# A change to a kernel

A Trainium2 kernel in raw Bass. Each change is traced through the code before it is run; then its result is given, and at the end why.

## The inputs

From the reference program:

~~~python
D_MODEL = 1024
BATCH = 1
SEQ = 256
DEPTH = 1
BLOCK = 128
EPS = 1e-6
MLA_HEADS = 8
MLA_NOPE = 64
MLA_ROPE = 32
MLA_V = 64
MLA_KV_RANK = 256
ROPE_THETA = 10000.0
DIL_PATTERNS = ((128, 1), (512, 4), (2048, 16))
N_DIL_GROUPS = 3
DIL_HEADS = 8
DIL_HEAD_DIM = 64
N_EXPERT_GROUPS = 4
EXPERTS_PER_GROUP = 8
N_EXPERTS = N_EXPERT_GROUPS * EXPERTS_PER_GROUP
TOP_K_EXPERT = 2
D_FF_EXPERT = 256
MLA_Q_COLS = MLA_HEADS * (MLA_NOPE + MLA_ROPE)
DIL_COLS = 3 * N_DIL_GROUPS * DIL_HEADS * DIL_HEAD_DIM
GATE_COLS = 2 * D_MODEL
IN_COLS = MLA_Q_COLS + MLA_KV_RANK + MLA_ROPE + DIL_COLS + GATE_COLS
DEPTH_2 = 2
HEAD_DIM = 128
MOBA_HEADS = 4
RET_HEADS = 4
MOBA_BLOCK = 256
MOBA_TOPK = 3
MOBA_QCHUNK = 32
RET_CHUNK = 128
CONV_WIDTH = 3
PEER_HEADS = 8
PEER_NKEYS = 128
PEER_NEXPERTS = PEER_NKEYS * PEER_NKEYS
PEER_TOPK = 16
PEER_DKEY = 256
PEER_TOKCHUNK = 128
N_EVEN = (DEPTH_2 + 1) // 2
N_ODD = DEPTH_2 // 2
MOBA_W = MOBA_HEADS * HEAD_DIM
RET_W = RET_HEADS * HEAD_DIM
def setup_inputs(seed=0):
    out = dict(first_inputs(seed))
    for name, value in second_inputs(seed + 1).items():
        if name != "x":
            out[name + "_2"] = value
    return out
def setup_inputs(seed=0):
    import zlib
    import numpy as np
    out = dict(_drawn_inputs(seed))
    spreads = {}
    factors = {'b_gate': 8.0,
     'q_norm_mla': 5.386,
     'k_norm_mla': 4.509,
     'q_norm_dil': 8.0,
     'b_router_group': 24.736,
     'b_router_expert': 3.621,
     'norm_ffn_2': 5.43,
     'final_norm_2': 8.004}
    for name, (base, spread) in spreads.items():
        noise = np.random.default_rng([zlib.crc32(name.encode()), seed]).standard_normal(out[name].shape)
        drawn = base * np.exp(spread * noise) if base else spread * noise
        out[name] = jnp.asarray(drawn.astype(out[name].dtype))
    for name, factor in factors.items():
        out[name] = (out[name] * factor).astype(out[name].dtype)
    return out
~~~

## The kernel

This version passes the check below. Parts that the changes do not touch are left out, as marked.

~~~python
from contextlib import ExitStack
import numpy as np
import concourse.bass as bass
from concourse import mybir
P = 128
F32 = mybir.dt.float32
I32 = mybir.dt.int32
U32 = mybir.dt.uint32
ALU = mybir.AluOpType
ACT = mybir.ActivationFunctionType
X = mybir.AxisListType.X
EPS = 1e-6
NEG = -1e30
T = 256
D = 1024
NSLOT = 6
NB = 9
NDIAG = 6
AHEAD = 5
MORE = 53
AR = 28672
ARENA = AR + 2184
H = 64
NX = 13
NMORE = 10
NTILE = 16
NOVER = 4
NT = NTILE + NOVER
NONE = 4095.0
IN_COLS = (0, 512) + tuple(1056 + 512 * j for j in range(13))
class Signal:
    def __init__(self, sem):
        self.sem, self.n, self.now, self.plan = sem, 0, {}, None
    def up(self, *names, by=1):
        self.n += by
        for name in names:
            self.now[name] = self.n
        return by
    def mark(self, name):
        self.now[name] = self.n
    def at(self, name):
        return self.now.get(name, 1) if self.plan is None else self.plan[name]
    def restart(self):
        self.plan, self.now, self.n = self.now, {}, 0
class Table:
    def __init__(self, missing):
        self.missing, self.now, self.plan = missing, {}, None
    def __setitem__(self, name, value):
        self.now[name] = value
    def __getitem__(self, name):
        return self.now.get(name, self.missing) if self.plan is None else self.plan[name]
    def all_of(self, name):
        return (self.now if self.plan is None else self.plan).get(name, ())
    def restart(self):
        self.plan, self.now = self.now, {}
class Counting:
    def __getattr__(self, name):
        return self
    def __call__(self, *args, **kw):
        return self
    def __enter__(self):
        return self
    def __exit__(self, *args):
        return None
    def __gt__(self, other):
        return self
def build(nc, a, out):
    ctx = ExitStack()
    with ctx:
        def sb(name, shape, dt=F32):
            return ctx.enter_context(nc.sbuf_tensor(name, shape, dt))
        signals, tables = [], []
        def signal(name):
            signals.append(Signal(ctx.enter_context(nc.semaphore(name))))
            return signals[-1]
        def table(missing):
            tables.append(Table(missing))
            return tables[-1]
        pe, ve, ac, po = signal("s_pe_done"), signal("s_dve_done"), signal("s_act_done"), signal("s_pool_done")
        landed = [signal(f"s_slot_landed{i}") for i in range(NSLOT + NX)]
        got = {}
        def fetched(name):
            if name not in got:
                got[name] = signal("s_got_" + name)
            return got[name]
        slot_of, spent = table(0), table((pe.sem, 1))
        emptied = table((ve.sem, 1))
        x = sb("x", [P, 2, D])
        xn = sb("xn", [P, 2, D])
        hT = sb("hT", [P, 8, T])
        ring = sb("ring", [P, NSLOT, 2048])
# ... lines 92 to 114 left out
        class Rings:
            def __init__(self):
                self.restart()
            def restart(self):
                self.bank, self.held, self.owner = 0, set(), [None] * 8
                self.slot, self.tile, self.slots = 0, [None] * (NSLOT + NX), range(NSLOT)
# ... lines 121 to 132 left out
            def next_slot(self, name, place=None):
                s = place
                if place is None:
# ... lines 136 to 207 left out
        def load(e, name, src, place=None):
            s, before = rings.next_slot(name, place)
            if before is not None:
                e.wait_ge(*spent[before])
            e.dma_start(place_of(s)[:, 0:src.shape[1]], src).then_inc(landed[s].sem, landed[s].up(name, by=16))
        def place_of(s):
            if s < NSLOT:
                return ring[:, s, :]
            return kept_tile if s == NSLOT else arena[:, 2048 * (s - NSLOT):2048 * (s - NSLOT + 1)]
# ... lines 217 to 225 left out
        def load_tiles(e, name, w, at_, c0, n, kn=8):
            for i, (k, m) in enumerate(parts(n, kn)):
                load(e, (name, c0, k), w[at_ + i])
        def product_part(e, name, c0, n, lhs, k, m, kn):
# ... lines 230 to 235 left out
            for c in range(2):
                b = bank_of[(name, c0, c)]
                before = bank_before[(name, c0, c)]
                if k == 0 and before is not None:
# ... lines 240 to 257 left out
        def chunk_product(e, kind, c0, c, k):
            name, s = (kind, c0, c), slot_of[(kind, c0, k)]
            if k == 0:
                _, before = rings.take(name, hold=True)
                if before is not None:
# ... lines 263 to 273 left out
        def turn(e, name, blocks):
            b, before = rings.take(name)
            if before is not None:
# ... lines 277 to 281 left out
        def pe_idle_work(e, name, n, cols):
            b, before = rings.take(("idle", name))
            if before is not None:
# ... lines 285 to 336 left out
        def sp_residual(e, n, w):
            for c0 in (0, 512):
                for k in (0, 4):
                    load(e, ("res" + n, c0, k), w[c0 // 256 + k // 4])
        def pe_residual(e, n, lhs, second, mid0, mid1, ready):
            def half(c, c0):
                name = ("res" + n, c0, "c", c)
                b, before = rings.take(name, hold=True)
                if before is not None:
# ... lines 346 to 391 left out
        def act_residual(e, n, mid0, mid1, free):
            e.wait_ge(ve.sem, ve.at(("res" + n, 512, "c", 0)))
            free(e)
# ... lines 395 to 424 left out
        def pe_pairs(e, tag, jobs, among):
            E, PT = E_of[tag], PT_of[tag]
            n_ = len(jobs) // 2
            def scores(i):
# ... lines 429 to 431 left out
                for at_, (b, h, g, col) in enumerate(plan):
                    name, part = (tag, "s", i, b), jobs[2 * i + h]["parts"][g]
                    if b not in seen:
                        seen.add(b)
                        _, before = rings.take(name)
                        if before is not None:
# ... lines 438 to 450 left out
            def values(i):
                c, k, m = jobs[2 * i]["c"], i % 4, blocks_of(jobs[2 * i])
                name = (tag, "o", c)
                if k == 0:
                    _, before = rings.take(name, hold=True)
                    if before is not None:
# ... lines 457 to 571 left out
        def sp_fill_step(e, c0, half):
            if c0 >= 5664 and half == 0:
                lo = c0 - 5664
                load(e, ("bias", c0), row(b_gate[lo:lo + 512], 512))
            load(e, ("in", c0, 4 * half), w_in[IN_AT[c0] + half])
# ... lines 577 to 633 left out
        def tensor_first(e):
# ... lines 635 to 691 left out
            for c in range(2):
                e.wait_ge(ve.sem, ve.at(("dil", "OT", c)))
                for c0 in (0, 512):
                    name, s = ("o_dil", c0, c), slot_of[("o_dil", c0, 0)]
                    _, before = rings.take(name)
                    if before is not None:
# ... lines 698 to 973 left out
        at = [0]
# ... lines 975 to 1003 left out
        homes = [ring[:, i, :] for i in range(NSLOT)] + [more[:, i, :] for i in range(NMORE)]
        homes += [xflat, hT[:, :, :].rearrange("p k t -> p (k t)"), gain[:, :, :].rearrange("p c n -> p (c n)")]
        XN_AT, HT_AT, GAIN_AT = [NSLOT + NMORE + i for i in range(3)]
        h_rows = nc.dram_tensor("h_rows", [T, D], F32).ap()
        y_rows = nc.dram_tensor("y_rows", [2 * T, D], F32).ap()
        xg_in = [signal(f"s_xg_landed{i}") for i in range(3)]
        ys_out = [signal(f"s_ys_stored{i}") for i in range(2)]
        xg_in2 = [signal(f"s_xg2_landed{i}") for i in range(3)]
        ys_out2 = [signal(f"s_ys2_stored{i}") for i in range(2)]
# ... lines 1013 to 1016 left out
        def sp_expert(e, n, h, part, second):
            name = ("x", n, h, part)
            s, before = rings.next_slot(name)
            if before is not None:
                e.wait_ge(*spent[before])
            elif s in (XN_AT, HT_AT):
                e.wait_ge(fetched("h_rows").sem, fetched("h_rows").at("all"))
                e.wait_ge(pe.sem, pe.at(("lg", 1)))
            elif s == GAIN_AT:
                e.wait_ge(ve.sem, ve.at(("xn", "ffn", 1)))
            elif s in (NSLOT + 1, NSLOT + 2):
# ... lines 1028 to 1033 left out
            elif isinstance(e, Counting):
# ... lines 1035 to 1053 left out
        def pe_tiles(e, lo, hi, came, also):
# ... lines 1055 to 1067 left out
            def up(n):
# ... lines 1069 to 1071 left out
                if before is not None:
# ... lines 1073 to 1085 left out
            def down(n):
                e.wait_ge(ac.sem, ac.at(("heT", n)))
                wt = weights(n, 2, 2)
                for hf in range(2):
                    b, before = rings.take(("down", n, hf))
                    if before is not None:
# ... lines 1092 to 1199 left out
        def sync_moe(e):
            sp_residual(e, "ffn", a["c_w_out"])
            r = rings.slot % NSLOT
            more_at = [NSLOT + i for i in range(NMORE)]
            rings.rotate(more_at[:1] + more_at[3:] + [(r + i) % NSLOT for i in range(2)] + more_at[1:3]
                         + [(r + i) % NSLOT for i in range(2, 6)] + [GAIN_AT, HT_AT, XN_AT])
            sp_tiles(e, 0, NTILE)
            over_branch(e, count_over(e), landed, lambda: sp_tiles(e, NTILE, NT))
            rings.narrow(NSLOT)
        def tensor_moe(e):
# ... lines 1210 to 1215 left out
            def router(e, c):
                b, before = rings.take(("lg", c), hold=True)
                if before is not None:
# ... lines 1219 to 1236 left out
            def bank(name):
                b, before = rings.take(name)
                if before is not None:
# ... lines 1240 to 1517 left out
            over_branch(e, count_over(e), [po], body)
            for c in range(2):
                pool_norm(e, "mix0", c)
        W1 = arena[:, 14336:17920]
        TAIL = 25811
        V0 = arena[:, TAIL:TAIL + 1024]
        K0 = arena[:, TAIL + 1024:TAIL + 2048]
        dec1 = arena[:, TAIL + 2048:TAIL + 3072].rearrange("p (h n) -> p h n", h=4)
        tab = arena[:, TAIL + 3072:TAIL + 3328].rearrange("p (s c n) -> p s c n", s=2, c=2)
        MO = arena[:, TAIL + 3328:TAIL + 4608]
        dec0 = arena[:, 1024:1536].rearrange("p (h n) -> p h n", h=4)
        dec = (dec0, dec1)
        C1 = arena[:, 19968:22016]
        tmp2 = C1
        RT = (arena[:, 23040:23552].rearrange("p (h n) -> p h n", h=4), W1[:, 0:1024].rearrange("p (h n) -> p h n", h=4))
        E2 = (MO[:, 0:512].rearrange("p (h n) -> p h n", h=4), MO[:, 0:1024].rearrange("p (h n) -> p h n", h=4))
        PT2 = (MO[:, 512:1024].rearrange("p (j n) -> p j n", j=4), W1[:, 1536:2560].rearrange("p (j n) -> p j n", j=8))
        junk = MO[:, 0:512]
        cat = xn
        catT = (hT[:, :, 0:P], hT[:, :, P:2 * P])
        w_e, w_e_out = a["c_even_w_in"], a["c_even_w_out"]
        KIND = (0, 512, 1536, 2048)
        AGAIN = (0, 512, 1536, 2048)
        AT0 = {0: 18432, 512: 18944, 1024: TAIL, 1536: 22016, 2048: 22528, 2560: TAIL + 512, 3072: 19456}
        RET = {0: [(0, 1, 2, 3)], 1: [(0, 1), (2, 3)]}
        def part2(c, lo, n):
            if c:
                return W1[:, lo:lo + n]
            at_ = AT0[lo - lo % 512] + lo % 512
            return arena[:, at_:at_ + n]
        def kind2(kind, c):
            if c:
                v = C1[:, 512 * kind:512 * kind + 512]
            elif kind % 2:
                v = K0[:, 256 * (kind - 1):256 * (kind - 1) + 512]
            else:
                v = arena[:, 256 * kind:256 * kind + 512]
            return v.rearrange("p (h t) -> p h t", h=4)
        def even_tile(c, c0, k):
            return ("again", c0, k) if c and c0 in AGAIN else ("even", c0, k)
        def join_tile(c, c0, k):
            return ("join again", c0, k) if c else ("join", c0, k)
        def sync_even(e):
            def bring(c, c0, k, place):
                load(e, even_tile(c, c0, k), w_e[c0 // 256 + k // 4], place)
            def bring_join(c, c0, k, place):
                load(e, join_tile(c, c0, k), w_e_out[c0 // 256 + k // 4], place)
            bring(0, 0, 0, 0)
            for c in range(2):
                e.wait_ge(fetched(f"yb{c}").sem, fetched(f"yb{c}").at("all"))
            for i, (c0, k) in enumerate([(0, 4), (512, 0), (512, 4), (1536, 0), (1536, 4)]):
                bring(0, c0, k, 1 + i)
            past(e, "moe", pe)
            e.wait_ge(po.sem, po.at("over"))
            for s in ys_out:
                e.wait_ge(s.sem, s.at("all"))
            bring(0, 2048, 0, NSLOT + 5)
            bring(0, 2048, 4, NSLOT + 6)
            bring_join(0, 0, 0, NSLOT + 3)
            bring_join(0, 512, 0, NSLOT + 4)
            e.wait_ge(ve.sem, ve.at(("x", "mix0", 1)))
            bring_join(0, 0, 4, NSLOT + 1)
            bring_join(0, 512, 4, NSLOT + 2)
            for i, c0 in enumerate((1024, 2560, 3072)):
                for k in (0, 4):
                    bring(0, c0, k, 2 * i + k // 4)
            bring(1, 0, 0, NSLOT + 5)
            bring(1, 0, 4, NSLOT + 6)
            load(e, ("wq", 0, 0), a["c_w_q"][0, 0], NSLOT + 3)
            load(e, ("wq", 0, 1), a["c_w_q"][0, 1], NSLOT + 4)
            bring(1, 512, 0, NSLOT + 1)
            bring(1, 512, 4, NSLOT + 2)
            bring(1, 1536, 0, NSLOT + 5)
            bring(1, 1536, 4, NSLOT + 6)
            bring(1, 2048, 0, NSLOT + 3)
            bring(1, 2048, 4, NSLOT + 4)
        def pe_even_in(e, c, c0, k):
            name, t = ("even", c0, c), even_tile(c, c0, k)
            if k == 0:
                _, before = rings.take(name, hold=True)
                if before is not None:
                    e.wait_ge(*emptied[before])
            wt = tile(e, t, 4)
            for i in range(4):
                r = e.matmul(banks[:, bank_of[name], :], hT[:, k + i, c * P:(c + 1) * P], wt[:, i, :],
                             start=(k + i == 0), stop=(k + i == 7))
            r.then_inc(pe.sem, pe.up(name))
            used(t)
            if k == 4:
                rings.drop(name)
        def pe_turn_kind(e, c, kind):
            lo = KIND[kind]
            e.wait_ge(ve.sem, ve.at(("rope2", 0 if lo < 1024 else 1536, c)))
            turn(e, ("k2", kind, c), [part2(c, lo + i * P, P) for i in range(4)])
        def pe_moba_scores(e, c, g):
            w_ = P * (c + 1)
            b, before = rings.take(("ms", c, g))
            if before is not None:
                e.wait_ge(*emptied[before])
            for kind in (0, 1):
                e.wait_ge(ac.sem, ac.at(("k2", kind, c)))
            for i, h in enumerate(RET[c][g]):
                for kc in range(c + 1):
                    r = e.matmul(banks[:, b, w_ * i + P * kc:w_ * i + P * (kc + 1)], kind2(0, c)[:, h, :],
                                 kind2(1, kc)[:, h, :], start=True, stop=True)
            r.then_inc(pe.sem, pe.up(("ms", c, g)))
        def pe_moba_turn(e, c, g):
            for h in RET[c][g]:
                e.wait_ge(ac.sem, ac.at(("exp2", c, h)))
            turn(e, ("mT", c, g), [E2[c][:, h, P * kc:P * (kc + 1)] for h in RET[c][g] for kc in range(c + 1)])
        def pe_moba_values(e, c, g):
            name = ("moba", "o", c)
            if g == 0:
                _, before = rings.take(name, hold=True)
                if before is not None:
                    e.wait_ge(*emptied[before])
                for kc in range(c + 1):
                    e.wait_ge(ac.sem, ac.at(("even", 1024, kc)))
            e.wait_ge(ac.sem, ac.at(("mT", c, g)))
            for h in RET[c][g]:
                for kc in range(c + 1):
                    r = e.matmul(banks[:, bank_of[name], P * h:P * (h + 1)], PT2[c][:, (c + 1) * h + kc, :],
                                 part2(kc, 1024 + P * h, P), start=(kc == 0), stop=(kc == c))
            r.then_inc(pe.sem, pe.up(name))
            if g == len(RET[c]) - 1:
                rings.drop(name)
        def pe_ret_scores(e, c, g):
            w_ = P * (c + 1)
            b, before = rings.take(("rs", c, g))
            if before is not None:
                e.wait_ge(*emptied[before])
            for kind in (2, 3):
                e.wait_ge(ac.sem, ac.at(("k2", kind, c)))
            for i, h in enumerate(RET[c][g]):
                for kc in range(c + 1):
                    r = e.matmul(banks[:, b, w_ * i + P * kc:w_ * i + P * (kc + 1)],
                                 kind2(3, kc)[:, h, :], kind2(2, c)[:, h, :], start=True, stop=True)
            r.then_inc(pe.sem, pe.up(("rs", c, g)))
        def pe_ret_values(e, c):
            b, before = rings.take(("ro", c))
            if before is not None:
# ... lines 1659 to 1667 left out
            r.then_inc(pe.sem, pe.up(("ro", c)))
        def pe_turn_cat(e, c, k):
            e.wait_ge(ve.sem, ve.at(("moba", "o", c) if k == 0 else ("cat", c)))
            turn(e, ("cat", c, k), [cat[:, c, P * (k + i):P * (k + i + 1)] for i in range(4)])
        def pe_join(e, c, c0, k):
            name, t = ("joined", c, c0), join_tile(c, c0, k)
            if k == 0:
                _, before = rings.take(name, hold=True)
                if before is not None:
                    e.wait_ge(*emptied[before])
            wt = tile(e, t, 4)
            e.wait_ge(ac.sem, ac.at(("cat", c, k)))
# ... lines 1680 to 1758 left out
        def dve_moba_joined(e, c):
# ... lines 1760 to 1765 left out
            e.tensor_tensor(cat[:, c, 0:512].rearrange("p (h n) -> p h n", h=4),
# ... lines 1767 to 1780 left out
        def dve_gated(e, c):
            cv = cat[:, c, 512:1024]
            e.wait_ge(ac.sem, ac.at(("even", 3072, c)))
            chain(e, ve)
            e.tensor_tensor(cv, banks[:, bank_of[("ro", c)], :], part2(c, 3072, 512), ALU.mult).then_inc(ve.sem, ve.up())
            emptied[("ro", c)] = (ve.sem, ve.n)
        def dve_cat(e, c):
            cv3 = cat[:, c, 512:1024].rearrange("p (h n) -> p h n", h=4)
            e.wait_ge(po.sem, po.at(("rms", c)))
            chain(e, ve)
            e.tensor_tensor(cv3, cv3, ssq[:, c, 0:4].unsqueeze(2).to_broadcast([P, 4, P]),
                            ALU.mult).then_inc(ve.sem, ve.up(("cat", c)))
# ... lines 1793 to 1850 left out
        def act_turned_cat(e, c, k):
            act_unload(e, ("cat", c, k), catT[c][:, k:k + 4, :], turned(("cat", c, k), P, 4))
        def scalar_even(e):
            act_turned_chunk(e, "mix0", 1)
            past(e, "moe", pe, ve, po)
            decay = a["c_decay"]
            for name, dst, src in (("tab", tab, a["c_rope2"]), ("dec0", dec0, decay[:, :, 0:P]),
                                   ("dec1", dec1, decay[:, :, P:3 * P])):
                g = fetched(name)
                e.dma_start(dst, src).then_inc(g.sem, g.up("all", by=16))
            gain_fetch(e, "ffn20")
            gain_fetch(e, "mix1")
            g = fetched("kt0")
            e.dma_start(kt, a["c_keys"][0]).then_inc(g.sem, g.up("all", by=16))
            g = fetched("conv")
            e.dma_start(cw, a["c_conv"]).then_inc(g.sem, g.up("all", by=16))
            for c0 in (0, 512, 1536):
                act_even_out(e, 0, c0)
            act_turned_kind(e, 0, 0)
            act_turned_kind(e, 0, 1)
            act_even_out(e, 0, 2048)
            act_moba_exp(e, 0, 0)
            act_even_out(e, 0, 1024)
            act_moba_turned(e, 0, 0)
            act_turned_kind(e, 0, 2)
            act_turned_kind(e, 0, 3)
            act_even_out(e, 0, 2560)
            act_turned_cat(e, 0, 0)
            e.wait_ge(ve.sem, ve.at(("rope2", 1536, 0)))
            e.wait_ge(pe.sem, pe.at(("ro", 0)))
            e.activation(tmp2[:, 0:512], banks[:, bank_of[("ro", 0)], :], ACT.Square).then_inc(ac.sem, ac.up(("rsq", 0)))
            act_even_out(e, 0, 3072)
            act_turned_cat(e, 0, 4)
            e.wait_ge(ve.sem, ve.at(("joined", 0, 512)))
            act_square(e, "ffn20", 0)
            act_turned_chunk(e, "ffn20", 0)
            act_score(e, 0, 0, (0,))
            act_key_score(e, 0, 0, (0,))
            act_score(e, 0, 1, (0,))
            act_key_score(e, 0, 1, (0,))
            act_even_out(e, 1, 0)
            act_texp(e, 0, 0, 0)
            act_even_out(e, 1, 512)
        def gpsimd_even(e):
            pool_rsqrt(e, ssq[:, 0, 0:4], ("rms", 0))
            pool_norm(e, "ffn20", 0)
        at[0] = 0
        rows = place(NB * 2 * D).rearrange("p (i d) -> p i d", i=NB)
        qp = [place(512) for _ in range(2)]
        sc0 = [place(256) for _ in range(2)]
        sc1 = [place(256) for _ in range(8)]
        cand = place(256)
        eq = place(256)
        diag = place(NDIAG * P).rearrange("p (i n) -> p i n", i=NDIAG)
        vals = place(32).rearrange("p (j n) -> p j n", j=2)
        ti = place(32).rearrange("p (j n) -> p j n", j=2)
        iu = place(32).bitcast(U32).rearrange("p (j n) -> p j n", j=2)
        pu, pu_hi, pu_lo = [place(16).bitcast(U32) for _ in range(3)]
        eix = place(256).bitcast(U32).rearrange("p (c n) -> p c n", c=2)
        af, e1, e2, below = place(16), place(16), place(16), place(16)
        gsum, grec, half_sum = place(1), place(1), place(1)
        kt = place(2048).rearrange("p (j n) -> p j n", j=16)
        assert at[0] == TAIL
        ub = place(D)
        yT = ub.rearrange("p (k t) -> p k t", k=8)
        bgb = place(512)
        uT = place(8 * 130).rearrange("p (k t) -> p k t", k=8)
        kept_tile = arena[:, at[0]:at[0] + 2048]
        assert at[0] + 2048 <= ARENA
        table_uv = a["c_rows"]
        row_in = [signal(f"s_row_landed{i}") for i in range(NB)]
        HEADS = {(0, 0): range(8), (0, 1): range(8), (1, 0): range(8), (1, 1): range(7, -1, -1)}
        SLOTS = [(L, c, h, k) for L in range(2) for c in range(2) for h in HEADS[L, c] for k in range(16)]
        SEG = 128
        moments = table(())
        LAST = len(SLOTS)
        w_q, w_odd, w_odd_out = a["c_w_q"], a["c_odd_w_in"], a["c_odd_w_out"]
        def on_dve(m):
            return m // SEG in (1, 2) and m % 4 == 3 or m >= LAST - 4 and m % 2 == 1
        OB = ((("cg", 0), ("hx", 0), ("bg", 0), ("cg", 1), ("hx", 1), ("bg", 1)),
              (("bg", 1), ("hx", 1), ("cg", 1), ("cg", 0), ("hx", 0), ("bg", 0)))
        part_at = {(c, *part): j for c in range(2) for j, part in enumerate(OB[c])}
        def factor(c, j):
            kind, hf = OB[c][j]
            if kind == "bg":
                return 0
            return 1 if j == min(part_at[c, "cg", hf], part_at[c, "hx", hf]) else 2
        KEPT = {("hx", 1, 0): NSLOT, ("hx", 1, 4): 3, ("bg", 1, 0): 4, ("bg", 1, 4): 5}
        KEPT_Q = {3: 4, 4: 5, 5: NSLOT, 6: 3, 7: None}
        def odd_tile(c, j, k):
            part = (*OB[c][j], k)
            return ("odd", "both", *part) if part in KEPT else ("odd", c, j, k)
        def q_tile(c, h):
            return ("wq", 1, "both", h) if h in KEPT_Q else ("wq", 1, c, h)
        OCOL = {"bg": 0, "cg": 1024, "hx": 2048}
        UNLOADED = ("out1", "in1", "kind1", "turn1", "side1", "scores", "turn_u", "in", "q")
        beside = {}
        choices_at = {0: (0, 0, 1, 5)}
        def put(p, *what):
            beside.setdefault(p, []).append(what)
        def norm_steps(p, n, c):
            put(p, "square", n, c)
            put(p + 1, "mean", n, c)
            put(p + 2, "normed", n, c)
        def head_steps(p, c, h):
            for i in range(8):
                put(p + i, "q", c, h, i)
            put(p + 9, "sc", c, h)
        put(0, "out1", 1536)
        put(3, "out1", 2048)
        for i, c0 in enumerate((1024, 2560, 3072)):
            for k in (0, 4):
                put((4, 7, 10, 14, 17, 21)[2 * i + k // 4], "in1", c0, k)
        for i in range(6):
            put(6 + i, "rope1", i)
        for kind in range(4):
            put(24 + kind, "kind1", kind)
        for g in range(2):
            put(30 + g, "moba1", g)
            put(32 + g, "ret1", g)
            put(36 + g, "turn1", g)
            put(39 + g, "value1", g)
        put(41, "kept1")
        put(42, "joined1")
        put(43, "mean1")
        put(44, "gated1")
        put(46, "cat1")
        put(47, "side1", 0)
        put(48, "side1", 4)
        for i, (c0, k) in enumerate(((0, 0), (0, 4), (512, 0), (512, 4))):
            put((49, 53, 56, 60)[i], "join1", c0, k)
        put(62, "joined", 1)
        norm_steps(63, "ffn20", 1)
        put(67, "turn", "ffn20", 1)
        put(70, "gain", "ffn21", "ffn20")
        SCORES = [(9, 2, (0,)), (19, 3, (0,)), (35, 4, (0,)), (51, 5, (0,)), (70, 6, (0, 1)), (84, 7, (0, 1)),
                  (92, 0, (1,)), (100, 1, (1,)), (106, 2, (1,)), (110, 3, (1,)), (114, 4, (1,)), (118, 5, (1,))]
        for p, h, cs_ in SCORES:
            put(p, "scores", h, cs_)
            put(p + 2, "key scores", h, cs_)
        asked = [(0, (0,)), (1, (0,))] + [(h, cs_) for _, h, cs_ in SCORES]
        asked_before = {q: [r for r in asked[:i] if r[0] % 2 == q[0] % 2][-1:] for i, q in enumerate(asked)}
        asked_last = [[r for r in asked if r[0] % 2 == i][-1] for i in range(2)]
        choices_at[13] = (0, 0, 2, 4)
        for j in range(3, 16):
            choices_at[16 * (j - 2) + 8 + (2 if j == 6 else 0)] = (0, j // 8, j % 8, 3)
        put(SEG + 2, "keys")
        for c in range(2):
            base = SEG * (c + 1)
            norm_steps(base + 4, "mix1", c)
            put(base + 5, "edge", c)
            put(base + 7, "turn", "mix1", c)
            for j in range(6):
                for k in range(8):
                    put(base + 9 + 8 * j + k, "in", c, j, k)
            for hf, at_u, at_b in ((0, 26, 34), (1, 50, 58)) if c == 0 else ((1, 34, 42), (0, 50, 58)):
                put(base + at_u, "turn_u", c, hf)
                for k in range(4):
                    put(base + at_u + 2 + k, "conv", c, 4 * hf + k)
                put(base + at_b, "turn_b", c, hf)
            for hf in range(2):
                for k in range(8):
                    put(base + 60 + 8 * hf + k, "out", c, hf, k)
            norm_steps(base + 76, "ffn21", c)
            put(base + 79, "turn", "ffn21", c)
            for i, h in enumerate(HEADS[1, c]):
                late = 4 if (c, h) == (0, 3) else 0
                head_steps(base + (81, 91)[i] if i < 2 else base + SEG + 16 * (i - 2) - 2 + late, c, h)
                choices_at[base + (100, 112)[i] if i < 2 else base + SEG + 16 * (i - 2) + 8 + late] = (1, c, h, 3)
        put(2 * SEG + 20, "gain", "fin", "mix1")
        norm_steps(3 * SEG + 4, "fin", 0)
        def sync_peer(e):
            load(e, ("wq", 0, 2), w_q[0, 2], 0)
            load(e, ("wq", 0, 3), w_q[0, 3], 1)
            load(e, ("wq", 0, 4), w_q[0, 4], 2)
            load(e, join_tile(1, 0, 0), w_e_out[0], 3)
            load(e, ("wq", 0, 5), w_q[0, 5], 4)
            load(e, join_tile(1, 0, 4), w_e_out[1], 5)
            load(e, join_tile(1, 512, 0), w_e_out[2], 3)
            load(e, join_tile(1, 512, 4), w_e_out[3], 5)
            load(e, ("wq", 0, 6), w_q[0, 6], 3)
            load(e, ("wq", 0, 7), w_q[0, 7], 5)
            for h in range(2):
                load(e, ("wq again", h), w_q[0, h], 5)
            e.wait_ge(ve.sem, ve.at(("joined", 1, 512)))
            for p in range(LAST):
                for what in beside.get(p, ()):
                    if what[0] == "in" and what[3] % 4 == 0:
                        _, c, j, k = what
                        part, hf = OB[c][j]
                        kept = KEPT.get((part, hf, k))
                        if kept is None or c == 0:
                            if kept == NSLOT:
                                rings.narrow(3)
                            load(e, odd_tile(c, j, k), w_odd[(OCOL[part] + 512 * hf) // 256 + k // 4], kept)
                    if what[0] == "out" and what[3] % 4 == 0:
                        _, c, hf, k = what
                        load(e, ("oddout", c, hf, k), w_odd_out[2 * hf + k // 4])
                    if what[0] == "q" and what[3] == 0:
                        _, c, h, _ = what
                        if c == 0 or h not in KEPT_Q:
                            load(e, q_tile(c, h), w_q[1, h], KEPT_Q.get(h))
        def pe_score(e, L, h, cs_):
            lo, hi = P * cs_[0], P * (cs_[-1] + 1)
            t = ("wq again", h) if h < 2 and cs_ == (1,) else ("wq", L, h)
            wt = tile(e, t, 8)
            if 1 in cs_:
                await_hT(e, "ffn20", 1)
            b, before = rings.take(("q", L, h, cs_))
            if before is not None:
                e.wait_ge(*emptied[before])
            for f in range(2):
                for k in range(8):
                    r = e.matmul(banks[:, b, f * T + lo:f * T + hi], wt[:, k, f * P:(f + 1) * P], hT[:, k, lo:hi],
                                 start=(k == 0), stop=(k == 7))
            r.then_inc(pe.sem, pe.up(("q", L, h, cs_)))
            used(t)
        def pe_key_score(e, L, h, cs_):
            b, before = rings.take(("sc", L, h, cs_))
            if before is not None:
                e.wait_ge(*emptied[before])
            g = fetched(f"kt{L}")
            e.wait_ge(g.sem, g.at("all"))
            e.wait_ge(ac.sem, ac.at(("q", L, h, cs_)))
            for c in cs_:
                for f in range(2):
                    r = e.matmul(banks[:, b, (2 * c + f) * P:(2 * c + f + 1) * P],
                                 qp[h % 2][:, f * T + c * P:f * T + (c + 1) * P], kt[:, 2 * h + f, :],
                                 start=True, stop=True)
            r.then_inc(pe.sem, pe.up(("sc", L, h, cs_)))
        def act_score(e, L, h, cs_):
            lo, hi = P * cs_[0], P * (cs_[-1] + 1)
            for h_, c_ in asked_before[h, cs_]:
                e.wait_ge(pe.sem, pe.at(("sc", L, h_, c_)))
            act_unload(e, ("q", L, h, cs_), qp[h % 2].rearrange("p (f t) -> p f t", f=2)[:, :, lo:hi],
                       banks[:, bank_of[("q", L, h, cs_)], :].rearrange("p (f t) -> p f t", f=2)[:, :, lo:hi])
        def act_key_score(e, L, h, cs_):
            e.wait_ge(pe.sem, pe.at(("sc", L, h, cs_)))
            b = bank_of[("sc", L, h, cs_)]
            if 0 in cs_:
                if h >= 2:
                    e.wait_ge(ve.sem, ve.at(("scfree", L, 0, h - 2)))
                e.copy(sc0[h % 2], banks[:, b, 0:256]).then_inc(ac.sem, ac.up(("sc", L, 0, h)))
            if 1 in cs_:
                e.copy(sc1[h], banks[:, b, 256:512]).then_inc(ac.sem, ac.up(("sc", L, 1, h)))
            emptied[("sc", L, h, cs_)] = (ac.sem, ac.n)
        def head_before(c, h):
            if c:
                return ("sc", 1, 1, h + 2) if h < 6 else ("sc", 1, 0, h)
            return ("sc", 1, 0, h - 2) if h >= 2 else ("sc", 0, *asked_last[h])
        def pe_beside(e, what):
            kind = what[0]
            if kind == "in1":
                pe_even_in(e, 1, what[1], what[2])
            if kind == "kind1":
                pe_turn_kind(e, 1, what[1])
            if kind == "moba1":
                pe_moba_scores(e, 1, what[1])
            if kind == "ret1":
                pe_ret_scores(e, 1, what[1])
            if kind == "turn1":
                pe_moba_turn(e, 1, what[1])
# ... lines 2113 to 2127 left out
            if kind == "in":
                _, c, j, k = what
                name, w = ("O", c, j), odd_tile(c, j, k - k % 4)
                if k == 0:
                    _, before = rings.take(name, hold=True)
                    if before is not None:
# ... lines 2134 to 2147 left out
            if kind == "turn_b":
                _, c, hf = what
                e.wait_ge(ac.sem, ac.at(("O", c, part_at[c, "bg", hf])))
                turn(e, ("bT", c, hf), [bgb[:, i * P:(i + 1) * P] for i in range(4)])
            if kind == "out":
                _, c, hf, k = what
                name, w = ("oddres", c, hf), ("oddout", c, hf, k - k % 4)
                if k == 0:
                    _, before = rings.take(name, hold=True)
                    if before is not None:
# ... lines 2158 to 2167 left out
            if kind == "q":
                _, c, h, i = what
                name = ("q", 1, c, h)
                if i == 0:
                    _, before = rings.take(name, hold=True)
                    if before is not None:
# ... lines 2174 to 2185 left out
            if kind == "sc":
                _, c, h = what
                b, before = rings.take(("sc", 1, c, h))
                if before is not None:
# ... lines 2190 to 2196 left out
        def act_beside(e, what):
# ... lines 2198 to 2208 left out
            if kind == "kept1":
                e.wait_ge(pe.sem, pe.at(("ro", 1)))
                for h in range(4):
                    e.activation(junk[:, P * h:P * (h + 1)], banks[:, bank_of[("ro", 1)], P * h:P * (h + 1)], ACT.Square,
# ... lines 2213 to 2233 left out
            if kind == "in" and what[3] == 7:
                _, c, j, _ = what
                kind_, hf = OB[c][j]
                if factor(c, j) != 2:
                    dst = bgb if kind_ == "bg" else ub[:, 512 * hf:512 * hf + 512]
# ... lines 2239 to 2407 left out
        def pe_value(e, m):
            L, c, h, k = SLOTS[m]
            first, last = m % SEG == 0, m == last_on_pe(m)
            if first:
                for hf in range(2):
                    _, before = rings.take(("acc", L, c, hf), hold=True)
                    if before is not None:
# ... lines 2415 to 2423 left out
        def dve_position(e, p, choices):
            moment[0] = p
            if p < LAST:
                L, c, h, k = SLOTS[p]
                b = row_of[p]
                e.wait_ge(row_in[b].sem, row_in[b].at(("uv", p)))
# ... lines 2430 to 2436 left out
                e.scalar_tensor_tensor(x[:, c, :], rows[:, row_of[p - 1], D:2 * D], hid3[:, c, h, k:k + 1],
                                       x[:, c, :], ALU.mult, ALU.add).then_inc(ve.sem, ve.up(("v", p - 1)))
            if p % SEG == 3 and p > 3:
                dve_collect(e, p - 4)
            for what in beside.get(p, ()):
                dve_beside(e, what)
            if p in choices_at:
                L, c, h, rate = choices_at[p]
                for _ in choices[0] if choices else ():
                    pass
                choices[:] = [dve_choose(e, L, c, h), rate]
            if choices:
                for _ in range(choices[1]):
                    next(choices[0], None)
        def dve_collect(e, m):
            L, c, _, _ = SLOTS[m]
            e.wait_ge(pe.sem, pe.at(("v", last_on_pe(m))))
            for hf in range(2):
                v = x[:, c, hf * 512:(hf + 1) * 512]
                chain(e, ve)
                e.tensor_tensor(v, v, banks[:, bank_of[("acc", L, c, hf)], :],
                                ALU.add).then_inc(ve.sem, ve.up(("x", "peer", L, c, hf), ("x", "peer", L, c)))
                emptied[("acc", L, c, hf)] = (ve.sem, ve.n)
        def dve_last_norm(e):
            s = ssn["fin"][:, 1:2]
            chain(e, ve)
            e.tensor_tensor_reduce(xn[:, 1, 512:1024], x[:, 1, 512:1024], x[:, 1, 512:1024], 1.0 / D, EPS, ALU.mult,
                                   ALU.add, half_sum).then_inc(ve.sem, ve.up())
            e.wait_ge(ac.sem, ac.at(("sq", "fin", 1)))
            chain(e, ve)
            e.tensor_scalar(s, s, 1.0 / D, half_sum, ALU.mult, ALU.add).then_inc(ve.sem, ve.up(("ms", "fin", 1)))
            g = fetched("gain_fin")
            e.wait_ge(g.sem, g.at("all"))
            e.wait_ge(po.sem, po.at(("ms", "fin", 1)))
            for c0 in (0, 512):
                e.scalar_tensor_tensor(xn[:, 1, c0:c0 + 512], x[:, 1, c0:c0 + 512], s,
                                       gain[:, gain_of["fin"], c0:c0 + 512], ALU.mult,
                                       ALU.mult).then_inc(ve.sem, ve.up(("xn", "fin", 1, c0)))
        def act_position(e, p):
            if p < LAST:
                L, c, h, k = SLOTS[p]
                hv = hid3[:, c, h, k:k + 1]
                e.wait_ge(ve.sem, ve.at(("u", p)))
                e.activation(hv, hv, ACT.Gelu).then_inc(ac.sem, ac.up(("gelu", p)))
                e.wait_ge(ve.sem, ve.at(("gate", L, c, h)))
                e.wait_ge(ac.sem, ac.at(("gelu", p)))
                e.activation(hv, hv, ACT.Copy, scale=top3[:, c, h, k:k + 1]).then_inc(ac.sem, ac.up(("w", p)))
                if not on_dve(p):
                    e_before = diag_before[p]
                    if e_before is not None:
                        e.wait_ge(pe.sem, pe.at(("v", e_before)))
                    e.wait_ge(ac.sem, ac.at(("w", p)))
                    e.activation(diag[:, diag_of[p], :], ident[:, :], ACT.Copy,
                                 scale=hv).then_inc(ac.sem, ac.up(("diag", p)))
            for what in beside.get(p - 1, ()):
                if what[0] in UNLOADED:
                    act_beside(e, what)
            for what in beside.get(p, ()):
                if what[0] not in UNLOADED:
                    act_beside(e, what)
            for L, c, h in moments.all_of(("texp", p)):
                act_texp(e, L, c, h)
        on_pe = [m for m in range(LAST) if not on_dve(m)]
        diag_of = {m: i % NDIAG for i, m in enumerate(on_pe)}
        diag_before = {m: on_pe[i - NDIAG] if i >= NDIAG else None for i, m in enumerate(on_pe)}
        free, last_in, row_of, row_before = [0, 1, 2, 5, 6, 3, 4], {}, [], []
        for m in range(LAST):
            if m == MORE:
                free[:0] = [7, 8]
            b = free.pop(0)
            free.append(b)
            row_of.append(b)
            row_before.append(last_in.get(b))
            last_in[b] = m
        first_tile = {1: ("again", 512, 0), 2: ("again", 512, 4), 3: ("again", 2048, 0), 4: ("again", 2048, 4),
                      5: ("again", 1536, 0), 6: ("again", 1536, 4)}
        def pool_ask(e, m):
            L, c, h, k = SLOTS[m]
            b, m_ = row_of[m], row_before[m]
            if m_ is not None:
                s = ve if on_dve(m_) else pe
                e.wait_ge(s.sem, s.at(("v", m_)))
            elif b in first_tile:
                e.wait_ge(*spent[first_tile[b]])
            elif b >= 7:
                e.wait_ge(ve.sem, ve.at(("cat", 1)))
                e.wait_ge(pe.sem, pe.at(("ro", 1)))
            e.wait_ge(ve.sem, ve.at(("eix", L, c, h)))
            e.indirect_dma_start(rows[:, b, :], None, table_uv,
                                 bass.IndirectOffsetOnAxis(ap=eix[:, c, 16 * h + k:16 * h + k + 1], axis=0)).then_inc(
                                     row_in[b].sem, row_in[b].up(("uv", m), by=16))
        def pe_peer(e):
            for p in range(LAST + 4):
                pe_position(e, p)
        def act_peer(e):
            for p in range(LAST + 4):
                act_position(e, p)
        def dve_peer(e):
            choices = []
            for p in range(LAST + 4):
                dve_position(e, p, choices)
        def pool_peer(e):
            for m in range(AHEAD):
                pool_ask(e, m)
            for p in range(LAST):
                if p + AHEAD < LAST:
                    pool_ask(e, p + AHEAD)
                for what in beside.get(p, ()):
                    if what[0] == "mean":
                        pool_norm(e, what[1], what[2])
                    if what[0] == "mean1":
                        pool_rsqrt(e, ssq[:, 1, 0:4], ("rms", 1))
        def sync(e):
            sync_first(e)
            sync_moe(e)
            sync_even(e)
            sync_peer(e)
            e.wait_ge(ve.sem, ve.at(("xn", "fin", 0)))
            g = fetched("out0")
            e.dma_start(out[0, 0:P, :], xn[:, 0, :]).then_inc(g.sem, g.up("all", by=16))
            g = fetched("out1")
            for c0 in (0, 512):
                e.wait_ge(ve.sem, ve.at(("xn", "fin", 1, c0)))
                e.dma_start(out[0, P:2 * P, c0:c0 + 512], xn[:, 1, c0:c0 + 512]).then_inc(g.sem, g.up("all", by=16))
            for c in range(2):
                g = fetched(f"out{c}")
                e.wait_ge(g.sem, g.at("all"))
        def tensor(e):
            tensor_first(e)
            tensor_moe(e)
            pe.mark("moe")
            still = gain[:, gain_of["ffn"], 0:512]
            pe_idle_work(e, "last rows", 8, still)
            for i in range(2):
                e.wait_ge(ys_out[i].sem, ys_out[i].at("all"))
            pe_idle_work(e, "results", 8, still)
            e.wait_ge(ve.sem, ve.at(("x", "mix0", 0)))
            pe_idle_work(e, "results added", 3, still)
            tensor_even(e)
            pe_peer(e)
        def vector(e):
            vector_first(e)
            ve.mark("first")
            vector_moe(e)
            ve.mark("moe")
            vector_even(e)
            dve_peer(e)
            dve_last_norm(e)
        def scalar(e):
            scalar_first(e)
            ac.mark("first")
            scalar_moe(e)
            ac.mark("moe")
            scalar_even(e)
# ... lines 2591 to 2650 left out
def kernel(**inputs):
# ... lines 2652 to 2672 left out
    w_q = np.asarray(data.pop("peer_w_q_2"))
    data["c_w_q"] = np.stack([by_tiles(w_q[i], range(0, 2048, 256), 256, 8) for i in range(2)])
# ... lines 2675 to 2688 left out
~~~

## The check

Each version is built for the chip and then run in the instruction-level simulator with its race detector on. The run must end, and the outputs must be finite and agree with the reference within bounds. A version can fail by a data race, a semaphore race, a deadlock, NaN or inf, wrong values, a read of memory that it has not written, or a refusal by the build. The simulator fills memory that was never written with NaN and refuses most reads of bytes that still belong to an earlier tile.

## Change 1, to the kernel above

~~~diff
--- before.py
+++ after.py
@@ -1583,8 +1583,15 @@
                     bring(0, c0, k, 2 * i + k // 4)
             bring(1, 0, 0, NSLOT + 5)
             bring(1, 0, 4, NSLOT + 6)
-            load(e, ("wq", 0, 0), a["c_w_q"][0, 0], NSLOT + 3)
-            load(e, ("wq", 0, 1), a["c_w_q"][0, 1], NSLOT + 4)
+            w_q = a["c_w_q"]
+            load(e, ("wq", 0, 2), w_q[0, 2], 0)
+            load(e, ("wq", 0, 3), w_q[0, 3], 1)
+            load(e, ("wq", 0, 4), w_q[0, 4], 2)
+            bring_join(1, 0, 0, 3)
+            load(e, ("wq", 0, 5), w_q[0, 5], 4)
+            bring_join(1, 0, 4, 5)
+            load(e, ("wq", 0, 0), w_q[0, 0], NSLOT + 3)
+            load(e, ("wq", 0, 1), w_q[0, 1], NSLOT + 4)
             bring(1, 512, 0, NSLOT + 1)
             bring(1, 512, 4, NSLOT + 2)
             bring(1, 1536, 0, NSLOT + 5)
@@ -2020,12 +2027,6 @@
         put(2 * SEG + 20, "gain", "fin", "mix1")
         norm_steps(3 * SEG + 4, "fin", 0)
         def sync_peer(e):
-            load(e, ("wq", 0, 2), w_q[0, 2], 0)
-            load(e, ("wq", 0, 3), w_q[0, 3], 1)
-            load(e, ("wq", 0, 4), w_q[0, 4], 2)
-            load(e, join_tile(1, 0, 0), w_e_out[0], 3)
-            load(e, ("wq", 0, 5), w_q[0, 5], 4)
-            load(e, join_tile(1, 0, 4), w_e_out[1], 5)
             load(e, join_tile(1, 512, 0), w_e_out[2], 3)
             load(e, join_tile(1, 512, 4), w_e_out[3], 5)
             load(e, ("wq", 0, 6), w_q[0, 6], 3)
~~~

### Trace

1. The diff has two hunks.
 - In `sync_even`, after `bring(1, 0, 4, NSLOT + 6)`: a local `w_q`, then six loads into ring slots 0, 1, 2, 3, 4, 5 (`wq` heads 2, 3, 4; join tile (1,0,0); `wq` head 5; join tile (1,0,4)). The `wq` heads 0 and 1 follow, still in `NSLOT + 3` and `NSLOT + 4`.
 - In `sync_peer`: the same six loads disappear from its head. Their names, sources and slots are unchanged.

2. Are names and operands intact? `bring_join(1, 0, 0, 3)` loads `join_tile(1,0,0)` from `w_e_out[0 // 256 + 0]`, index 0. `bring_join(1, 0, 4, 5)` gives index 1. Both equal the removed lines. The local `w_q` is `a["c_w_q"]`, the same array as the later closure variable. Readers still find every tile under its name, so this closes.

3. Is the order of contents within each slot preserved? Slot 3 receives even (2560,4), join again (0,0), join again (512,0), then head 6. Slot 5 receives even (3072,4), join again (0,4), join again (512,4), then head 7. The loads now moved behind them use only `NSLOT + 1` to `NSLOT + 6`, so each slot's sequence is as before and `landed` counts agree. No overwrite appears.

4. What does the first moved load wait for? The loop `for i, c0 in enumerate((1024, 2560, 3072))` places tiles in `2 * i + k // 4`: 1024 in slots 0 and 1, 2560 in 2 and 3, 3072 in 4 and 5. `load` executes `e.wait_ge(*spent[before])`, so head 2 into slot 0 waits on `spent[("even", 1024, 0)]`.

5. Which use sets that value? `even_tile(c, c0, k)` returns an "again" name only for c0 in `AGAIN = (0, 512, 1536, 2048)`. For 1024, 2560 and 3072, both c = 0 and c = 1 read the same `("even", c0, k)`. `pe_even_in` calls `used(t)` for each. The body of `used` is left out, but `Table.__setitem__` keeps the latest value per name and `restart` makes that the plan. A slot holding a tile with two readers has to wait for the second.

6. When is the second reader? `put((4, 7, 10, 14, 17, 21)[...], "in1", c0, k)` puts c = 1 tile (1024,0) at position 4, (1024,4) at 7, (2560,0) at 10, (2560,4) at 14, (3072,0) at 17 and (3072,4) at 21. These run through `pe_beside` in `pe_peer`, after `tensor_even(e)`. The SP queue therefore stands at the first moved load until TensorE reaches position 4, and at the sixth until position 21.

7. Does anything before position 4 need what SP issues behind this wait? Behind it stand `wq` heads 0 and 1, and again tiles 512, 1536 and 2048. ACT in `scalar_even` runs `act_score(e, 0, 0, (0,))`, which unloads bank `("q", 0, 0, (0,))`. `pe_score` makes that bank from `tile(e, ("wq", 0, 0), 8)`. It also runs `act_even_out(e, 1, 512)`, whose producer reads `("again", 512, k)`. Neither product appears among the `beside` items: "scores" begins at head 2 and "in1" lists only 1024, 2560, 3072. They belong to `tensor_even`, ahead of `pe_peer`.

8. Could TensorE reach position 4 by another path, since `tensor_even` is left out? Pool gives an independent link: `pool_ask` for m = 1 uses `row_of[1] = 1`, and `first_tile[1]` is `("again", 512, 0)`, so it waits for that tile to be spent. The tile's load is behind SP's wait. Without row 1, `dve_position(1)` stops at `row_in`, ACT has no `("u", 1)`, and no diag for that position is made. ACT itself is held earlier, in `scalar_even`, on head 0's query.

9. The circle with numbers: SP waits for the c = 1 read of slot 0 at position 4; TensorE is still before it, waiting for head 0 to land in `NSLOT + 3`; that DMA is not issued until SP passes. Under the old order heads 0 and 1 and all again tiles were issued first, so SP's wait on slot 0 held nothing that position 4 needs. The Trainium skill's page on debugging hangs lists an unsatisfiable set of semaphore waits as a cause of a hang.

10. Weighing: contents, names and shapes hold. The circular wait depends on no timing and comes before any output store. The forecast is a deadlock, with SP stopped at the load of `("wq", 0, 2)` and TensorE at the first tile queued behind it.

Verdict before the run: it deadlocks (chance of passing: 3 in 100).

### Result

The version deadlocked.

~~~text
DeadlockException: Deadlock detected!
simulate(): machine quiescent with 15 timeline(s) still parked — deadlock:
  Core 0: SP waits for PE, PE waits for SP.
  The program has branches, so an instruction said to be still to come may never run.
  Core 0: SP is stuck at I-657 (DMACopy, kernel.py:212): s_pe_done (Sem100) is 411
~~~

## Why change 1 failed

Another version passed the same check. Against the failing version (the hunks that bear on the fault; 6 others are left out):

~~~diff
--- before.py
+++ after.py
@@ -1583,15 +1583,8 @@
                     bring(0, c0, k, 2 * i + k // 4)
             bring(1, 0, 0, NSLOT + 5)
             bring(1, 0, 4, NSLOT + 6)
-            w_q = a["c_w_q"]
-            load(e, ("wq", 0, 2), w_q[0, 2], 0)
-            load(e, ("wq", 0, 3), w_q[0, 3], 1)
-            load(e, ("wq", 0, 4), w_q[0, 4], 2)
-            bring_join(1, 0, 0, 3)
-            load(e, ("wq", 0, 5), w_q[0, 5], 4)
-            bring_join(1, 0, 4, 5)
-            load(e, ("wq", 0, 0), w_q[0, 0], NSLOT + 3)
-            load(e, ("wq", 0, 1), w_q[0, 1], NSLOT + 4)
+            load(e, ("wq", 0, 0), a["c_w_q"][0, 0], NSLOT + 3)
+            load(e, ("wq", 0, 1), a["c_w_q"][0, 1], NSLOT + 4)
             bring(1, 512, 0, NSLOT + 1)
             bring(1, 512, 4, NSLOT + 2)
             bring(1, 1536, 0, NSLOT + 5)
@@ -2027,6 +2021,12 @@
         put(2 * SEG + 20, "gain", "fin", "mix1")
         norm_steps(3 * SEG + 4, "fin", 0)
         def sync_peer(e):
+            load(e, ("wq", 0, 2), w_q[0, 2], 0)
+            load(e, ("wq", 0, 3), w_q[0, 3], 1)
+            load(e, ("wq", 0, 4), w_q[0, 4], 2)
+            load(e, join_tile(1, 0, 0), w_e_out[0], 3)
+            load(e, ("wq", 0, 5), w_q[0, 5], 4)
+            load(e, join_tile(1, 0, 4), w_e_out[1], 5)
             load(e, join_tile(1, 512, 0), w_e_out[2], 3)
             load(e, join_tile(1, 512, 4), w_e_out[3], 5)
             load(e, ("wq", 0, 6), w_q[0, 6], 3)
~~~

`load` executes `e.wait_ge(*spent[before])` on the SP queue. Slot 0 last received `("even", 1024, 0)`. `even_tile` gives that name for both c, because 1024 is not in `AGAIN`. The tile's last reader is therefore the c = 1 product, placed by `put` at position 4 through `"in1"`, inside `pe_peer`. The moved `load(e, ("wq", 0, 2), w_q[0, 2], 0)` waits for that read.

Behind it on SP stand `("wq", 0, 0)`, `("wq", 0, 1)` and the again tiles of 512, 1536 and 2048. The c = 0 queries and c = 1 products need these, and `scalar_even` unloads queries of heads 0 and 1 and the product of 512 before the position loop. TensorE waits for a tile SP has not issued, while SP waits for TensorE.

The message shows this: SP and PE wait for each other, and SP is stuck in a `DMACopy` with `s_pe_done` at 411. It names no tile, so slot 0 as the stuck load is likely rather than shown.

The repair puts heads 0 and 1 back directly after `bring(1, 0, 4, NSLOT + 6)` and the six loads at the head of `sync_peer`. The needed tiles are then issued first, which cures the cycle.

The rule comes from the code. The Trainium skill's page on debugging hangs lists unsatisfiable semaphore waits as a cause, so a chip would hang too (not run).

The trace in hindsight. The cause was reached in steps 5 to 7: the shared `("even", 1024, 0)` name, its second read at position 4, and the tiles queued behind SP's wait. Recounted: tiles (2560,4) and (3072,4) fall in slots 3 and 5, the `"in1"` positions are 4, 7, 10, 14, 17, 21, and `row_of[1]` is 1. Step 5 infers `used` and step 7 infers `tensor_even`, both left out. "waiting for head 0" in step 9 is likely; the message confirms the SP and PE cycle but not which tile TensorE lacked. The result settles that the wait cannot be satisfied.

To carry over. When loads into reused slots move earlier on one issuing queue, find the last reader of each slot's old tile, then check whether reaching that reader needs a tile whose load now stands behind the wait.
